# A change to a kernel

A Trainium2 kernel in raw Bass. Each change is traced through the code before it is run; then its result is given, and at the end why.

## The inputs

From the reference program:

~~~python
D_MODEL = 1024
BATCH = 1
SEQ = 256
DEPTH = 1
DEC_BATCH = 8
DEC_SEQ = 1
PAST_LEN = 2048
PAGE_SIZE = 128
D_CONV = D_MODEL // 2
CONV_GROUPS = 4
CONV_WIDTH = 3
D_REC = D_MODEL // 2
N_REC_HEADS = 4
HEAD_K = D_REC // N_REC_HEADS
HEAD_V = D_REC // N_REC_HEADS
D_MIX = D_CONV + D_REC
CHUNK = 64
N_META = 16
N_EXPERTS = 32
TOP_K = 4
D_FF = D_MODEL
SWIGLU_LIMIT = 7.0
SWIGLU_ALPHA = 1.702
EPS = 1e-5
SPLIT_SIZES = (D_CONV, D_CONV, D_CONV, D_REC, D_REC, D_REC, D_REC)
SPLIT_POINTS = tuple(int(p) for p in np.cumsum(SPLIT_SIZES)[:-1])
D_IN = sum(SPLIT_SIZES)
kernel_name = "hymba_conv_hgrn2_moe_step"
_drawn_inputs = setup_inputs
def setup_inputs(seed: int = 0) -> dict:
    key = jax.random.key(seed)
    ks = jax.random.split(key, 20)
    f32 = jnp.float32
    nrm = lambda k, shape, s: jax.random.normal(k, shape, f32) * s
    return {
        "x_prompt": nrm(ks[0], (BATCH, SEQ, D_MODEL), 1.0),
        "x_sample": nrm(ks[1], (DEC_BATCH, DEC_SEQ, D_MODEL), 1.0),
        "state_conv": nrm(ks[2], (DEPTH, DEC_BATCH, CONV_WIDTH - 1, D_CONV), 1.0),
        "state_rec": nrm(ks[3], (DEPTH, DEC_BATCH, N_REC_HEADS, HEAD_K, HEAD_V), 0.5),
        "meta_tokens": nrm(ks[4], (N_META, D_MODEL), 1.0),
        "norm_mix": 1.0 + nrm(ks[5], (DEPTH, D_MODEL), 0.02),
        "w_in": nrm(ks[6], (DEPTH, D_MODEL, D_IN), D_MODEL ** -0.5),
        "conv_w": nrm(ks[7], (DEPTH, CONV_WIDTH, D_CONV), CONV_WIDTH ** -0.5),
        "rec_lower_bound": nrm(ks[8], (DEPTH + 1, D_REC), 0.1),
        "rec_norm": 1.0 + nrm(ks[9], (DEPTH, D_REC), 0.02),
        "w_out": nrm(ks[10], (DEPTH, D_MIX, D_MODEL), D_MIX ** -0.5),
        "norm_ffn": 1.0 + nrm(ks[11], (DEPTH, D_MODEL), 0.02),
        "router_w": nrm(ks[12], (DEPTH, D_MODEL, N_EXPERTS), D_MODEL ** -0.5),
        "router_b": nrm(ks[13], (DEPTH, N_EXPERTS), 0.01),
        "expert_w1": nrm(ks[14], (DEPTH, N_EXPERTS, D_MODEL, 2 * D_FF), D_MODEL ** -0.5),
        "expert_b1": nrm(ks[15], (DEPTH, N_EXPERTS, 2 * D_FF), 0.01),
        "expert_w2": nrm(ks[16], (DEPTH, N_EXPERTS, D_FF, D_MODEL), D_FF ** -0.5),
        "expert_b2": nrm(ks[17], (DEPTH, N_EXPERTS, D_MODEL), 0.01),
        "norm_final": 1.0 + nrm(ks[18], (D_MODEL,), 0.02),
    }
def setup_inputs(seed=0):
    import zlib
    import numpy as np
    out = dict(_drawn_inputs(seed))
    spreads = {}
    factors = {'rec_norm': 2.934,
     'expert_b1': 8.0,
     'expert_b2': 8.0,
     'norm_final': 8.447,
     'router_b': 3.802}
    for name, (base, spread) in spreads.items():
        noise = np.random.default_rng([zlib.crc32(name.encode()), seed]).standard_normal(out[name].shape)
        drawn = base * np.exp(spread * noise) if base else spread * noise
        out[name] = __import__('jax').numpy.asarray(drawn.astype(out[name].dtype))
    for name, factor in factors.items():
        out[name] = (out[name] * factor).astype(out[name].dtype)
    return out
~~~

## The kernel

This version passes the check below. Parts that the changes do not touch are left out, as marked.

~~~python
import concourse.bass as bass
from concourse import mybir
from contextlib import ExitStack
F32 = mybir.dt.float32
BF16 = mybir.dt.bfloat16
U32 = mybir.dt.uint32
I32 = mybir.dt.int32
ALU = mybir.AluOpType
ACT = mybir.ActivationFunctionType
AX = mybir.AxisListType
P = 128
D = 1024
KT = D // P
HALF = D // 2
NS, NM, NP = 8, 16, 256
S0C, P0C = 0, NS + NM
TOK = NS + NM + NP
NT = NP + NS
HEADS = 4
E = 32
TOPK = 4
CAP = 64
PASSES = -(-NT // CAP)
LEVELS = 7
EPS = 1e-5
LIMIT = 7.0
ALPHA = 1.702
BG, CG, HV, QG, FX, IV, OG = range(7)
ORDER = [2, 0, 1]
TILE_COL = [P0C, P0C + P, 0]
TILE_ROWS = [P, P, NS + NM]
WIDE = [4 * P, 4 * P, P]
def bcast(ap, shape):
    return ap.to_broadcast(shape)
def build_step(nc, x_prompt, x_sample, state_conv, state_rec, meta_tokens, norm_mix, w_in, conv_w,
# ... lines 36 to 39 left out
    with ctx:
        def sem(name):
            return ctx.enter_context(nc.semaphore(name))
        w1r = ctx.enter_context(nc.sbuf_tensor("w1r", [P, 8, 2048], F32))
        w2r = ctx.enter_context(nc.sbuf_tensor("w2r", [P, 8, 2048], F32))
        ARENA = 20440 + 0
        mem = ctx.enter_context(nc.sbuf_tensor("mem", [P, ARENA], F32))
        top = [0]
        def take(n):
            a = top[0]
            top[0] += n
            assert top[0] <= ARENA, top[0]
            return mem[:, a:a + n]
# ... lines 53 to 68 left out
        qC = take(2 * 512)
# ... lines 70 to 79 left out
        def cut(ap, n):
            return ap.rearrange("p (a n) -> p a n", n=n)
        def from_(ap, n, at=0):
            return mem[:, ap.offset + at:ap.offset + at + n]
        spans3, blocks3 = cut(spans, P), cut(blocks, P)
        lb3, xT3, kk3, logf3, vtok3, sog3 = cut(lb2, 512), cut(xT, TOK), cut(kk, 512), cut(logf, 512), cut(vtok, 512), cut(sog, 512)
        qC3, kkC3, qS3, kS3, qhat3, srec3 = cut(qC, 512), cut(kkC, 512), cut(qS, 32), cut(kS, NS), cut(qhat, 512), cut(srec, 512)
        bx3, yT3, router3 = cut(bx, TOK), cut(yT, TOK), cut(router_sb, E)
# ... lines 88 to 108 left out
        ex3 = cut(hi[:, 0:1024], 512)
        wl3 = cut(hi[:, 1024:2048], 512)
        sc3 = cut(hi[:, 2048:3072], 512)
        vdiag = hi[:, 3072:4096]
        s0 = lo.rearrange("p (h b v) -> p h b v", h=HEADS, b=NS)
        ftmp3 = cut(yT[:, 0:1536], 512)
        lbtmp = yT[:, 1536:2048]
        v_heads = lb2[:, 512:1024]
        lb_s3 = cut(from_(ctmp, 2 * P), P)
        tail3 = cut(yT[:, 1120:2144], 512)
        fS3 = cut(lb2[:, 256:256 + HEADS * NS], NS)
        ssum = from_(kkC, 1024)
        hs_tmp = from_(qC, 512)[0:NS, :]
        crow = qhat[0:2 * NS, 0:512]
        ncrow = lb2[0:2 + 2 * NS, 512:1024]
        sogS, oS = lb2[:, 0:128], lb2[:, 128:256]
        h3 = cut(from_(kk, 3 * D), D)
        hn3 = cut(from_(vtok, 3 * D), D)
        hnT3 = cut(xT[:, 0:KT * NT], NT)
        gffn = qhat
        b2_sb = bx[0:E, 0:D]
        route = from_(spans, 2 * LEVELS * P)
        logits3 = cut(route[:, 0:96], E)
        top8 = cut(route[:, 96:120], 8)
        idx8 = cut(route[:, 120:144].bitcast(U32), 8)
# ... lines 134 to 146 left out
        ones = route[:, 800:800 + P]
        combT = route[0:E, 928:928 + NT]
        logitT = route[:, 1200:1200 + NT]
        eq_all = from_(qhat, 3 * TOPK * E).rearrange("p (i j e) -> p i j e", i=3, j=TOPK)
# ... lines 151 to 162 left out
        ps = ctx.enter_context(nc.psum_tensor("ps", [P, 8, 512], F32))
        psA = ps[:, 0:2, :].rearrange("p a n -> p (a n)")
        x_in = [sem(f"x_in{i}") for i in range(3)]
        gain_in, lb_in, crow_in, s0_in, const_in, xres_in, gffn_in, b2_in, gfin_in = [
            sem(n) for n in ("gain_in", "lb_in", "crow_in", "s0_in", "const_in", "xres_in",
                             "gffn_in", "b2_in", "gfin_in")]
# ... lines 169 to 191 left out
        state_ps, state_sb, o_ps, osq_sb, oss_sb, ortd_sb, yrec_sb, yT_ps, yTrec_sb, hs_sb = [
            sem(n) for n in ("state_ps", "state_sb", "o_ps", "osq_sb", "oss_sb", "ortd_sb", "yrec_sb", "yT_ps",
                             "yTrec_sb", "hs_sb")]
        vdiag_sb, outer_ps, snew_sb, os_ps, os_sb = [
            sem(n) for n in ("vdiag_sb", "outer_ps", "snew_sb", "os_ps", "os_sb")]
        mix_ps, h_sb, h_sq, hrstd_act, hn_sb, hnT_ps, hnT_act, hnT_dve, logit_ps = [
            sem(n) for n in ("mix_ps", "h_sb", "h_sq", "hrstd_act", "hn_sb", "hnT_ps", "hnT_act", "hnT_dve",
                             "logit_ps")]
# ... lines 200 to 205 left out
        w1_used, w2_used, b1_used, glu_sb, sig_sb, lin_sb, gl_sb, act_sb, actT_ps, actT_sb, y_sb = [
            sem(n) for n in ("w1_used", "w2_used", "b1_used", "glu_sb", "sig_sb", "lin_sb", "gl_sb", "act_sb",
                             "actT_ps", "actT_sb", "y_sb")]
        rows_ps, added, late_sb, fin_sum, fin_sb, route_const = [
            sem(n) for n in ("rows_ps", "added", "late_sb", "fin_sum", "fin_sb", "route_const")]
        STEPS = [(c, l) for c in range(2) for l in range(LEVELS + 1)]
        PIECES = []
# ... lines 213 to 222 left out
        PROJ = [(g, j) for j in range(4) for g in (BG, HV)] + [(CG, j) for j in range(4)]
        SCHEDULE = []
# ... lines 225 to 228 left out
        SCORES = [p for p in PIECES if p[0] in ("diag", "score")]
        def score_no(s):
            return SCORES.index(("score", s))
        def w_group(g):
            return w_in[0].rearrange("(t p) n -> p t n", p=P)[:, :, g * 512:(g + 1) * 512]
        def slots(ring, a):
            return ring[:, a:a + 2, :].rearrange("p a n -> p (a n)")
# ... lines 236 to 238 left out
        wout_sb = [cut(slots(w1r, 6), D), cut(slots(w2r, 0), D)]
        w1_v = expert_w1[0].rearrange("e (t p) n -> e t p n", p=P)
        w2_v = expert_w2[0].rearrange("e (r a p) n -> e r p a n", a=2, p=P)
        block = ctx.enter_context(nc.Block())
        def run_passes(eng, first, later):
            first(0)
            eng.wait_ge(max_sb, 1)
            most = eng.value_load(maxcount_i[0:1, 0:1], min_val=0, max_val=NT)
            with eng.If(most > CAP):
                with eng.Fori(1, PASSES) as c:
                    with eng.If(most > c * CAP):
                        later(c)
        def each_expert(eng, c, body, start=0):
            with eng.Fori(start, E // 2 - 1) as i:
                for k in range(2):
                    body(c, i, k, False)
            body(c, E // 2 - 1, 0, False)
            body(c, E // 2 - 1, 1, True)
        def num(c, i, k):
            return c * E + i * 2 + k
        def use(c, i):
            return c * (E // 2) + i
        @block.sync
        def _(sp):
# ... lines 263 to 271 left out
            sp.dma_start(w_sb[HV], w_group(HV)).then_inc(win_in[HV], 16)
            sp.wait_ge(xT_ps, KT)
            for h in range(HEADS):
                sp.dma_start(s0[:, h], state_rec[0, :, h].rearrange("b k v -> k b v")).then_inc(s0_in, 16)
# ... lines 276 to 278 left out
            sp.wait_ge(q_ps, HEADS)
            sp.dma_start(wout_sb[0], wout_v[:, 0:4, :]).then_inc(wout_in[0], 16)
            sp.wait_ge(iv_ps, 3)
            sp.dma_start(wout_sb[1], wout_v[:, 4:8, :]).then_inc(wout_in[1], 16)
            def load_w1(t, e):
                sp.dma_start(w1r[:, t, :], w1_v[e, t]).then_inc(w1_in[t], 16)
            def load_w2(k, r, e):
                sp.dma_start(cut(w2r[:, 4 * k + r, :], D), w2_v[e, r]).then_inc(w2_in[4 * k + r], 16)
            def load_b1(e):
                sp.dma_start(b1r, expert_b1[0, e:e + 1, :] if isinstance(e, int)
                             else expert_b1[0, bass.ds(e, 1), :]).then_inc(b1_in, 16)
            sp.wait_ge(og_ps, 3)
            load_w2(0, 2, 0)
# ... lines 292 to 323 left out
            def load(c, i, k, last):
                n = num(c, i, k)
                e = i * 2 + k
                sp.wait_ge(b1_used, n)
                load_b1(e)
                for t in range(8):
                    sp.wait_ge(w1_used, n * 8 - 7 + t)
                    load_w1(t, e)
                for r in range(4):
                    sp.wait_ge(w2_used, n * 4 - 7 + r)
                    load_w2(k, r, e)
            run_passes(sp, lambda c: each_expert(sp, c, load, start=1), lambda c: each_expert(sp, c, load))
            for i in range(2):
                sp.wait_ge(fin_sb, i + 1)
                sp.dma_start(y_prompt[0, i * P:(i + 1) * P, :], h3[:, i]).then_inc(out_done, 16)
            sp.wait_ge(fin_sb, 3)
            sp.dma_start(y_sample[:, 0, :], h3[0:NS, 2]).then_inc(out_done, 16)
            sp.wait_ge(conv_out, 32)
            sp.wait_ge(rec_out, 16)
            sp.wait_ge(out_done, 16 * 3)
        @block.gpsimd
        def _(pool):
            linked = [0]
            def link(ins):
                linked[0] += 1
                ins.then_inc(pool_link, 1)
                pool.wait_ge(pool_link, linked[0])
            def keep(ap, op, base, chan, pattern, fill=0.0):
                return pool.affine_select(out=ap, in_=ap, compare_op=op, fill=fill, base=base,
                                          pattern=pattern, channel_multiplier=chan)
# ... lines 354 to 394 left out
            for i in range(2):
                pool.dma_start(h3[:, i], x_prompt[0, i * P:(i + 1) * P, :]).then_inc(xres_in, 16)
            pool.dma_start(h3[0:NS, 2], x_sample[:, 0, :]).then_inc(xres_in, 16)
            pool.wait_ge(o_ps, 2)
            pool.dma_start(gffn, norm_ffn[0].unsqueeze(0).to_broadcast([P, D])).then_inc(gffn_in, 16)
            pool.wait_ge(nconv_sb, 1)
            pool.wait_ge(yconv_sb, 4)
            pool.dma_start(b2_sb, expert_b2[0]).then_inc(b2_in, 16)
            pool.wait_ge(ncrow_sb, 1)
            pool.dma_start(new_conv_prompt[0, 0], ncrow[0:2, :]).then_inc(conv_out, 16)
# ... lines 405 to 413 left out
            pool.memset(row_valid, 1.0)
            pool.memset(ones_b, 1.0)
            pool.memset(strict_b, 1.0)
            link(pool.memset(stack, 0.0))
            pool.affine_select(out=row_valid[:, 2:3], in_=row_valid[:, 2:3], compare_op=ALU.is_ge, fill=0.0,
                               base=NS - 1, pattern=[[0, 1]], channel_multiplier=-1)
            keep(strict_b, ALU.is_ge, -1, -1, [[1, P]])
            for g in range(4):
                last = keep(stack, ALU.not_equal, -32 * g, 1, [[-1, E]], 1.0)
                if g < 3:
                    link(last)
            last.then_inc(route_const, 1)
            pool.wait_ge(rows_ps, 3)
            pool.dma_start(gfin, norm_final.unsqueeze(0).to_broadcast([P, D])).then_inc(gfin_in, 16)
        @block.scalar
        def _(act):
            act.dma_start(gain_rows[0:8, :], norm_mix[0].rearrange("(t p) -> t p", p=P)).then_inc(gain_in, 16)
            act.dma_start(gain_rows[8:20, :], conv_w[0].rearrange("j (g p) -> (j g) p", p=P)).then_inc(gain_in, 16)
            act.dma_start(gain_rows[20:24, :], rec_norm[0].rearrange("(g p) -> g p", p=P)).then_inc(gain_in, 16)
            act.dma_start(crow, state_conv[0].rearrange("b i n -> (b i) n")).then_inc(crow_in, 16)
            act.dma_start(lb2, rec_lower_bound.rearrange("a n -> (a n)").unsqueeze(0).to_broadcast([P, D]))\
                .then_inc(lb_in, 16)
            act.wait_ge(ident_sb, 1)
            act.activation(small[:, 110:111], small[:, 111:112], ACT.Square)
            for i in range(3):
                r = TILE_ROWS[i]
                act.wait_ge(x_in[i], 32 if i == 2 else 16)
                last = act.activation(xn3[0:r, i], x3[0:r, i], ACT.Square, accum_out=ssq[0:r, i:i + 1])
                last.then_inc(x_sq, 1)
# ... lines 443 to 449 left out
            act.wait_ge(gains_sb, 1)
            for t in range(0, KT, 2):
                act.wait_ge(xT_ps, t + 1)
                act.activation(xT3[:, t], ps[:, t, 0:TOK], ACT.Copy, scale=gmix[:, t:t + 1]).then_inc(xT_act, 1)
            act.wait_ge(lb_sub, 1)
            act.activation(lb2, lb2, ACT.Exp).then_inc(lb_exp, 1)
# ... lines 456 to 462 left out
            for i in range(3):
                act.wait_ge(iv_ps, i + 1)
                act.activation(vtok3[:, i, 0:WIDE[i]], ps[:, 5 + i, 0:WIDE[i]], ACT.Copy).then_inc(v_sb, 1)
            for h in range(HEADS):
                act.wait_ge(q_ps, h + 1)
                act.activation(qC3.rearrange("p c (h t) -> p c h t", h=HEADS)[:, :, h],
                               ps[:, h % 2, P0C:TOK].rearrange("p (c t) -> p c t", c=2), ACT.Copy)
                act.activation(qS3[:, h], ps[:, h % 2, 0:32], ACT.Copy).then_inc(q_sb, 1)
            for i in range(2):
                act.wait_ge(og_ps, i + 1)
# ... lines 473 to 476 left out
            for i in range(2):
                act.wait_ge(kkT_ps, i + 1)
                act.activation(kkC3[:, i], ps[:, i, :], ACT.Copy).then_inc(kkT_sb, 1)
            act.wait_ge(kkT_ps, 3)
            act.activation(kS3, ps[:, 5, 0:P].rearrange("p (h b) -> p h b", h=HEADS)[:, :, 0:NS],
                           ACT.Copy).then_inc(kkT_sb, 1)
            tails = 0
            for what, a in SCHEDULE:
                if what == "proj" and a[0] == BG:
                    j = a[1]
                    act.wait_ge(bg_ps, j + 1)
                    if j:
                        act.wait_ge(bx_sb, j)
                    act.activation(ctmp, ps[:, 5, 0:TOK], ACT.Copy).then_inc(bg_sb, 1)
                if what == "span":
                    act.wait_ge(span_ps, a + 1)
# ... lines 493 to 499 left out
                        act.wait_ge(khat_sb, tails - 2)
                    act.activation(tail3[:, tails % 2, 0:WIDE[a]], ps[:, 4, 0:WIDE[a]], ACT.Exp)\
                        .then_inc(tail_exp, 1)
            for c in range(2):
                act.wait_ge(o_ps, c + 1)
                act.activation(ex3[:, c], ps[:, c, :], ACT.Square).then_inc(osq_sb, 1)
            act.wait_ge(os_sb, 1)
            act.activation(tail3[:, 0, 0:P], oS, ACT.Square, accum_out=ossq[:, 8:9]).then_inc(osq_sb, 1)
            act.wait_ge(oss_sb, 2)
            act.wait_ge(osq_sb, 3)
            act.activation(orstd, ossq, ACT.Sqrt, bias=eps_col, scale=1.0 / P).then_inc(ortd_sb, 1)
            act.wait_ge(mix_ps, 1)
            act.activation(hs_tmp, ps[32:32 + NS, 2, :], ACT.Copy).then_inc(hs_sb, 1)
            for n, i in enumerate(ORDER):
                r = [P, P, NS][i]
                act.wait_ge(h_sb, n + 1)
                act.activation(hn3[0:r, i], h3[0:r, i], ACT.Square, accum_out=hssq[0:r, i:i + 1]).then_inc(h_sq, 1)
                act.wait_ge(h_sq, n + 1)
                act.activation(hrstd[0:r, i:i + 1], hssq[0:r, i:i + 1], ACT.Sqrt, bias=eps_col[0:r],
                               scale=1.0 / D).then_inc(hrstd_act, 1)
            act.wait_ge(hnT_ps, 1)
            act.activation(hnT3[:, :, 2 * P:NT], ps[:, 3, 0:KT * NS].rearrange("p (t b) -> p t b", t=KT), ACT.Copy)
            for i in range(2):
                act.wait_ge(hnT_ps, i + 2)
                act.activation(hnT3[:, 0:4, i * P:(i + 1) * P],
                               ps[:, (0, 6)[i], :].rearrange("p (t b) -> p t b", t=4), ACT.Copy).then_inc(hnT_act, 1)
            act.wait_ge(logitT_ps, 1)
            act.activation(logitT, ps[:, 2, 0:NT], ACT.Copy).then_inc(logitT_sb, 1)
            act.wait_ge(gate_sub, 1)
            act.activation(gate4, gate4, ACT.Exp).then_inc(gate_exp, 1)
            def copy_xg(n):
                act.wait_ge(xg_ps, n + 1)
                act.activation(xg, ps[:, 2, :], ACT.Copy).then_inc(xg_sb, 1)
            def copy_xgT(n):
                act.wait_ge(xgT_ps, n + 1)
                act.activation(xgT3.rearrange("p (a q) s -> p q a s", a=2),
                               ps[:, 2, :].rearrange("p (q a s) -> p q a s", q=4, a=2), ACT.Copy)\
                    .then_inc(xgT_sb, 1)
            def expert(c, i, k, last):
                n = num(c, i, k)
                act.wait_ge(glu_sb, n + 1)
                act.activation(sig, glu, ACT.Sigmoid, scale=ALPHA).then_inc(sig_sb, 1)
                act.wait_ge(ohgT_ps, n + 1)
                act.activation(ohgT, ps[:, 3, 0:NT], ACT.Copy).then_inc(ohgT_sb, 1)
                if not last:
                    copy_xg(n + 1)
                act.wait_ge(actT_ps, n + 1)
                act.activation(actT3, ps[:, 4, :].rearrange("p (c s) -> p c s", c=4), ACT.Copy)\
                    .then_inc(actT_sb, 1)
                if not last:
                    copy_xgT(n + 1)
                act.wait_ge(w2_used, n * 4 + 4)
                act.activation(ysb, ps[:, 3, :], ACT.Copy).then_inc(y_sb, 1)
            def first_pass(c):
                act.wait_ge(conv_out, 32)
                copy_xg(0)
                act.wait_ge(combT_ps, 1)
                act.activation(combT, ps[0:E, 5, 0:NT], ACT.Copy).then_inc(combT_sb, 1)
                copy_xgT(0)
                each_expert(act, c, expert)
            def later_pass(c):
                copy_xg(c * E)
                copy_xgT(c * E)
                each_expert(act, c, expert)
            run_passes(act, first_pass, later_pass)
            act.wait_ge(fin_sum, 1)
            act.activation(late0, late[CAP:CAP + NS, :], ACT.Copy).then_inc(late_sb, 1)
            for i in range(3):
                r = [P, P, NS][i]
                if i == 2:
                    act.wait_ge(fin_sum, 2)
                act.activation(fsq[0:r], h3[0:r, i], ACT.Square, accum_out=fssq[0:r, i:i + 1]).then_inc(h_sq, 1)
                act.wait_ge(h_sq, 3 + i + 1)
                act.activation(frstd[0:r, i:i + 1], fssq[0:r, i:i + 1], ACT.Sqrt, bias=eps_col[0:r],
                               scale=1.0 / D).then_inc(hrstd_act, 1)
        @block.vector
        def _(dve):
            linked = [0]
            def link(ins):
                linked[0] += 1
                ins.then_inc(dve_link, 1)
                dve.wait_ge(dve_link, linked[0])
# ... lines 582 to 591 left out
            for i in range(3):
                r = TILE_ROWS[i]
                dve.wait_ge(rstd_x, i + 1)
                link(dve.reciprocal(rstd[0:r, i:i + 1], rstd[0:r, i:i + 1]))
                dve.tensor_scalar(xn3[0:r, i], x3[0:r, i], rstd[0:r, i:i + 1], None, ALU.mult).then_inc(xn_sb, 1)
            dve.wait_ge(lb_in, 16)
            link(dve.tensor_tensor(lbtmp, lb3[:, 0], lb3[:, 1], ALU.max))
# ... lines 599 to 745 left out
            for c in range(2):
                by_head = lambda ap: ap.rearrange("p (h v) -> p h v", h=HEADS)
                link(dve.tensor_tensor(by_head(ex3[:, c]), by_head(ps[:, c, :]),
                                       bcast(orstd[:, 4 * c:4 * c + 4].unsqueeze(2), [P, HEADS, P]), ALU.mult))
                dve.tensor_tensor(sog3[:, c], ex3[:, c], sog3[:, c], ALU.mult).then_inc(yrec_sb, 1)
            dve.scalar_tensor_tensor(oS, oS, orstd[:, 8:9], sogS, ALU.mult, ALU.mult).then_inc(yrec_sb, 1)
            for c in range(2):
                dve.wait_ge(yT_ps, c + 1)
                at = TILE_COL[c]
                dve.tensor_tensor(yT3[:, 4:8, at:at + P],
                                  ps[:, (3, 0)[c], :].rearrange("p (h t) -> p h t", h=HEADS),
                                  bcast(grec.unsqueeze(2), [P, HEADS, P]), ALU.mult).then_inc(yTrec_sb, 1)
            dve.wait_ge(yT_ps, 3)
            dve.tensor_tensor(yT3[:, 4:8, 0:NS], ps[:, 1, 0:P].rearrange("p (h b) -> p h b", b=32)[:, :, 0:NS],
                              bcast(grec.unsqueeze(2), [P, HEADS, NS]), ALU.mult).then_inc(yTrec_sb, 1)
            dve.wait_ge(xres_in, 48)
            dve.wait_ge(gffn_in, 16)
            for n, i in enumerate(ORDER):
                r = [P, P, NS][i]
                dve.wait_ge(mix_ps, n + 1)
                if i < 2:
                    b = (6, 4)[i]
                    dve.tensor_tensor(h3[:, i], h3[:, i], ps[:, b:b + 2, :].rearrange("p a n -> p (a n)"),
                                      ALU.add).then_inc(h_sb, 1)
                else:
                    dve.tensor_tensor(h3[0:NS, 2, 0:HALF], h3[0:NS, 2, 0:HALF], ps[0:NS, 2, :], ALU.add)
                    dve.wait_ge(hs_sb, 1)
                    dve.tensor_tensor(h3[0:NS, 2, HALF:D], h3[0:NS, 2, HALF:D], hs_tmp, ALU.add).then_inc(h_sb, 1)
                dve.wait_ge(hrstd_act, n + 1)
                link(dve.reciprocal(hrstd[0:r, i:i + 1], hrstd[0:r, i:i + 1]))
                dve.scalar_tensor_tensor(hn3[0:r, i], h3[0:r, i], hrstd[0:r, i:i + 1], gffn[0:r],
                                         ALU.mult, ALU.mult).then_inc(hn_sb, 1)
            for i in range(2):
                dve.wait_ge(hnT_ps, i + 2)
                dve.tensor_copy(hnT3[:, 4:8, i * P:(i + 1) * P],
                                ps[:, (1, 7)[i], :].rearrange("p (t b) -> p t b", t=4)).then_inc(hnT_dve, 1)
            dve.wait_ge(route_const, 1)
            dve.wait_ge(logit_ps, 3)
            dve.tensor_copy(logits3[:, 0:2], ps[:, 7, 0:2 * E].rearrange("p (i e) -> p i e", e=E))
            link(dve.tensor_copy(logits3[0:NS, 2], ps[0:NS, 7, 2 * E:3 * E]))
# ... lines 786 to 807 left out
            link(dve.scalar_tensor_tensor(posm3, pos, 1.0, member3, ALU.add, ALU.mult))
            link(dve.tensor_scalar(posm3, posm3, -1.0, None, ALU.add))
            def one_hots(n, k, e):
                col = bass.ds(e, 1)
                dve.tensor_tensor(oh4[:, k], bcast(posm3[:, :, col], [P, 3, CAP]),
                                  bcast(iota64.unsqueeze(1), [P, 3, CAP]), ALU.is_equal).then_inc(oh_sb, 1)
                dve.wait_ge(oh_sb, n + 1)
                for half in range(2):
                    last = dve.tensor_tensor(ohg4[:, k, :, CAP * half:CAP * half + CAP], oh4[:, k],
                                             bcast(comb3[:, :, col], [P, 3, CAP]), ALU.mult)
                last.then_inc(ohg_sb, 1)
            def add_rows(nth):
                dve.wait_ge(rows_ps, nth * 3 + 1)
                dve.tensor_tensor(h3[:, 0], h3[:, 0], ps[:, 6:8, :].rearrange("p a n -> p (a n)"), ALU.add)\
                    .then_inc(added, 1)
                dve.wait_ge(rows_ps, nth * 3 + 2)
                dve.tensor_tensor(h3[:, 1], h3[:, 1], ps[:, 4:6, :].rearrange("p a n -> p (a n)"), ALU.add)\
                    .then_inc(added, 1)
                dve.wait_ge(rows_ps, nth * 3 + 3)
                dve.tensor_tensor(h3[0:NS, 2, 0:HALF], h3[0:NS, 2, 0:HALF], ps[0:NS, 3, :], ALU.add)
                dve.tensor_tensor(late[CAP:CAP + NS, :], late[CAP:CAP + NS, :], ps[CAP:CAP + NS, 3, :], ALU.add)\
                    .then_inc(added, 1)
            def expert(c, i, k, last, adds=None):
                n = num(c, i, k)
                if not last:
                    if adds != "biases":
                        dve.wait_ge(ohgT_ps, n)
                    one_hots(n + 1, 1 - k, i * 2 + k + 1)
                if adds != "none":
                    add_rows(n)
                dve.wait_ge(w1_used, n * 8 + 8)
                dve.tensor_scalar(glu, psA[:, 0:D:2], LIMIT, None, ALU.min).then_inc(glu_sb, 1)
                dve.tensor_scalar(lin, psA[:, 1:D:2], -LIMIT, LIMIT, ALU.max, ALU.min).then_inc(lin_sb, 1)
                dve.wait_ge(lin_sb, n + 1)
                dve.scalar_tensor_tensor(lin, lin, 1.0, glu, ALU.add, ALU.mult).then_inc(gl_sb, 1)
                dve.wait_ge(gl_sb, n + 1)
                dve.wait_ge(sig_sb, n + 1)
                dve.tensor_tensor(act, lin, sig, ALU.mult).then_inc(act_sb, 1)
            def first_pass(c):
                dve.wait_ge(rec_out, 16)
                one_hots(0, 0, 0)
                link(dve.tensor_reduce(maxcount, ps[:, 6, 3 * E:4 * E], AX.X, ALU.max))
                dve.tensor_copy(maxcount_i, maxcount).then_inc(max_sb, 1)
                link(dve.memset(late[CAP:CAP + NS, :], 0.0))
                expert(c, 0, 0, False, adds="biases")
                expert(c, 0, 1, False)
                each_expert(dve, c, expert, start=1)
                add_rows(E)
            def later_pass(c):
                dve.wait_ge(ohgT_ps, c * E)
                dve.tensor_scalar(posm3, posm3, -float(CAP), None, ALU.add).then_inc(pos_moved, 1)
                dve.wait_ge(pos_moved, c)
                one_hots(c * E, 0, 0)
                expert(c, 0, 0, False, adds="none")
                expert(c, 0, 1, False)
                each_expert(dve, c, expert, start=1)
                add_rows(c * E + E)
            run_passes(dve, first_pass, later_pass)
            dve.memset(small[:, 91:92], 0.0).then_inc(fin_sum, 1)
            dve.wait_ge(late_sb, 1)
            dve.tensor_tensor(h3[0:NS, 2, HALF:D], h3[0:NS, 2, HALF:D], late0, ALU.add).then_inc(fin_sum, 1)
            dve.wait_ge(gfin_in, 16)
            for i in range(3):
                r = [P, P, NS][i]
                dve.wait_ge(hrstd_act, 3 + i + 1)
                link(dve.reciprocal(frstd[0:r, i:i + 1], frstd[0:r, i:i + 1]))
                dve.scalar_tensor_tensor(h3[0:r, i], h3[0:r, i], frstd[0:r, i:i + 1], gfin[0:r],
                                         ALU.mult, ALU.mult).then_inc(fin_sb, 1)
        @block.tensor
        def _(pe):
            mm = pe.matmul
            pe.wait_ge(ident_sb, 1)
            pe.wait_ge(gain_in, 48)
# ... lines 881 to 886 left out
            for i in range(3):
# ... lines 888 to 891 left out
                for t in range(KT):
                    r, at = TILE_ROWS[i], TILE_COL[i]
                    last = pe.transpose(ps[:, t, at:at + r], xn3[0:r, i, t * P:(t + 1) * P], ident[0:r, 0:r])
                    if i == 2:
                        last.then_inc(xT_ps, 1)
            def rows_of(g, i, bank, done, first=False):
                at = TILE_COL[i]
                for t in range(KT):
                    if first:
                        pe.wait_ge((xT_act, xT_dve)[t % 2], max(t // 2 + 1, 2 - t % 2))
                    last = mm(ps[:, bank, :], xT3[:, t, at:at + P], w_sb[g][:, t, :],
                              start=(t == 0), stop=(t == KT - 1))
                last.then_inc(done, 1)
            def stacked(g, bank, done):
                for t in range(KT):
                    for h in range(HEADS):
                        last = mm(ps[32 * h:32 * h + 32, bank, 0:P], xT3[:, t, 0:32],
                                  w_sb[g][:, t, h * P:(h + 1) * P], start=(t == 0), stop=(t == KT - 1))
                last.then_inc(done, 1)
            def columns_of(g, j, bank, done):
                pe.wait_ge(win_in[g], 16)
                for t in range(KT):
                    last = mm(ps[:, bank, 0:TOK], w_sb[g][:, t, j * P:(j + 1) * P], xT3[:, t, :],
                              start=(t == 0), stop=(t == KT - 1))
                last.then_inc(done, 1)
# ... lines 917 to 946 left out
            for what, a in SCHEDULE:
                if what == "proj":
                    g, j = a
                    bank, done, used = {BG: (5, bg_ps, bg_sb), HV: (6, hv_ps, bx_sb), CG: (7, cg_ps, yconv_sb)}[g]
                    pe.wait_ge(*((used, j) if j else (kkT_sb, 3)))
                    columns_of(g, j, bank, done)
                if what == "span":
# ... lines 954 to 1009 left out
            def recur(c):
                pe.wait_ge(state_sb, c + 1)
                for h in range(HEADS):
                    at = slice(h * P, (h + 1) * P)
                    mm(ps[:, c, at], sc3[:, c, at], vtok3[:, c, at], start=True, stop=False)
                    last = mm(ps[:, c, at], qhat3[:, c, at], srec3[:, c, at], start=False, stop=True)
                last.then_inc(o_ps, 1)
            pe.wait_ge(score_sb, len(SCORES))
            pe.wait_ge(snew_sb, 2 * HEADS)
            for h in range(HEADS):
                for n in range(2):
                    last = mm(ps[32 * h:32 * h + 32, 2 + n, :], qS3[:, h],
                              s0[:, h].rearrange("p b v -> p (b v)")[:, n * 512:(n + 1) * 512],
                              start=True, stop=True)
# ... lines 1024 to 1030 left out
            last.then_inc(ncrow_ps, 1)
            def mix(i, first):
                for n in range(2):
                    for t in range(4):
                        k = t if first else 4 + t
                        last = mm(ps[:, (6, 4)[i] + n, :], yT3[:, k, TILE_COL[i]:TILE_COL[i] + P],
                                  wout_sb[k // 4][:, t, n * 512:(n + 1) * 512], start=(k == 0), stop=(k == KT - 1))
                return last
            def mix_samples(first):
                for t in range(4):
                    for n in range(2):
                        k = t if first else 4 + t
                        last = mm(ps[32 * n:32 * n + NS, 2, :], yT3[:, k, 0:NS],
                                  wout_sb[k // 4][:, t, n * 512:(n + 1) * 512], start=(k == 0), stop=(k == KT - 1))
                return last
            pe.wait_ge(wout_in[0], 16)
            pe.wait_ge(state_sb, 3)
            mix(0, True).then_inc(mixc_ps, 1)
            pe.wait_ge(ncrow_sb, 1)
            mix(1, True).then_inc(mixc_ps, 1)
            pe.wait_ge(os_sb, 1)
            mix_samples(True).then_inc(mixc_ps, 1)
            for c in range(2):
                pe.wait_ge(yrec_sb, c + 1)
                for h in range(HEADS):
                    last = pe.transpose(ps[:, (3, 0)[c], h * P:(h + 1) * P], sog3[:, c, h * P:(h + 1) * P], ident)
# ... lines 1057 to 1060 left out
            pe.wait_ge(yTrec_sb, 3)
            mix_samples(False).then_inc(mix_ps, 1)
            mix(0, False).then_inc(mix_ps, 1)
            def turn_rows(n, i, bank):
                r = [P, P, NS][i]
                out = ps[:, bank:bank + 2, :].rearrange("p a n -> p (a n)")
                pe.wait_ge(hn_sb, n + 1)
                for t in range(KT):
                    last = pe.transpose(out[:, t * r:(t + 1) * r], hn3[0:r, i, t * P:(t + 1) * P], ident[0:r, 0:r])
                last.then_inc(hnT_ps, 1)
            turn_rows(0, 2, 3)
            mix(1, False).then_inc(mix_ps, 1)
            turn_rows(1, 0, 0)
            turn_rows(2, 1, 6)
# ... lines 1075 to 1078 left out
            order = [(0, 0), (1, 0), (0, 1), (1, 1)]
            def bias(half, n2):
                col = half * D + n2 * 512
                return mm(psA[64 * half:64 * half + 64, n2 * 512:(n2 + 1) * 512], ones[0:1, 0:CAP],
                          b1r[:, col:col + 512], start=True, stop=False)
            def biases(n):
                pe.wait_ge(b1_in, n * 16 + 16)
                for half, n2 in order:
                    last = bias(half, n2)
                last.then_inc(b1_used, 1)
# ... lines 1089 to 1093 left out
            for i in range(3):
                r = [P, P, NS][i]
                out = ps[0:r, 7, i * E:(i + 1) * E]
                mm(out, ones[0:1, 0:r], rbrow, start=True, stop=False)
                mm(out, logitT[:, i * P:i * P + r], stack, start=False, stop=True).then_inc(logit_ps, 1)
            biases(0)
            pe.wait_ge(member_sb, 1)
            for i in range(3):
                for m in range(i + 1):
                    mm(ps[:, 6, i * E:(i + 1) * E], strict_b if m == i else ones_b, member_b3[:, m],
                       start=(m == 0), stop=(m == i))
            for m in range(3):
                last = mm(ps[:, 6, 3 * E:4 * E], ones_b, member_b3[:, m], start=(m == 0), stop=(m == 2))
            last.then_inc(pos_ps, 1)
            def pick(n, k):
                pe.wait_ge(oh_sb, n + 1)
                for i in range(3):
                    r = [P, P, NS][i]
                    for half in range(2):
                        last = mm(ps[64 * half:64 * half + 64, 2, :], oh4[0:r, k, i],
                                  hn3[0:r, i, half * HALF:(half + 1) * HALF], start=(i == 0), stop=(i == 2))
                last.then_inc(xg_ps, 1)
            def turn(n):
                pe.wait_ge(xg_sb, n + 1)
                for q in range(4):
                    last = pe.transpose(ps[:, 2, q * P:(q + 1) * P], xg[:, q * P:(q + 1) * P], ident)
                last.then_inc(xgT_ps, 1)
            def expert(c, i, k, last, adds=None):
                n = num(c, i, k)
                pe.wait_ge(xgT_sb, n + 1)
                for t in range(KT):
                    pe.wait_ge(w1_in[t], n * 16 + 16)
                    for half, n2 in order:
                        col = half * D + n2 * 512
                        done = mm(psA[64 * half:64 * half + 64, n2 * 512:(n2 + 1) * 512],
                                  xgT3[:, t], w1r[:, t, col:col + 512], start=False, stop=(t == KT - 1))
                    done.then_inc(w1_used, 1)
                    if t < 3 and adds != "none":
                        if adds == "biases":
                            rows(0, t, lambda half: combT, lambda half: b2_sb[:, half * HALF:(half + 1) * HALF])
                        else:
                            y_rows(n, t)
                pe.wait_ge(ohg_sb, n + 1)
                pe.wait_ge(added, n * 3 + 3)
                for m in range(3):
                    r = [P, P, NS][m]
                    done = pe.transpose(ps[:, 3, m * P:m * P + r], ohg4[0:r, k, m], ident[0:r, 0:r])
                done.then_inc(ohgT_ps, 1)
                if not last:
                    pick(n + 1, 1 - k)
                pe.wait_ge(act_sb, n + 1)
                for q in range(4):
                    done = pe.transpose(ps[:, 4, q * P:(q + 1) * P], act[:, q * P:(q + 1) * P], ident)
                done.then_inc(actT_ps, 1)
                pe.wait_ge(actT_sb, n + 1)
                pe.wait_ge(ohgT_sb, n + 1)
                if not last:
                    pe.wait_ge(b1_in, n * 16 + 32)
                for t in range(KT):
                    if t % 2 == 0:
                        pe.wait_ge(w2_in[4 * k + t // 2], use(c, i) * 16 + 16)
                    for half in range(2):
                        col = (t % 2) * D + half * HALF
                        done = mm(ps[64 * half:64 * half + 64, 3, :],
                                  actT3[:, t % 4, 64 * (t // 4):64 * (t // 4) + 64],
                                  w2r[:, 4 * k + t // 2, col:col + HALF], start=(t == 0), stop=(t == KT - 1))
                    if t % 2:
                        done.then_inc(w2_used, 1)
                    if t < 4 and not last:
                        done = bias(*order[t])
                        if t == 3:
                            done.then_inc(b1_used, 1)
                if not last:
                    turn(n + 1)
            def rows(nth, m, left, right):
                r = [P, P, NS][m]
                out = [ps[:, 6:8, :], ps[:, 4:6, :]][m] if m < 2 else None
                for half in range(2):
                    to = out[:, half] if m < 2 else ps[CAP * half:CAP * half + NS, 3, :]
                    last = mm(to, left(half)[:, m * P:m * P + r], right(half), start=True, stop=True)
                last.then_inc(rows_ps, 1)
            def y_rows(nth, m):
                if m == 0:
                    pe.wait_ge(y_sb, nth)
                    pe.wait_ge(added, nth * 3 - 2)
                if m == 1:
                    pe.wait_ge(added, nth * 3)
                rows(nth, m, lambda half: ohgT[64 * half:64 * half + 64], lambda half: ysb[64 * half:64 * half + 64])
            def rows_after(nth):
                for m in range(3):
                    y_rows(nth, m)
            def first_pass(c):
                pick(0, 0)
                pe.wait_ge(comb_sb, 1)
                for i in range(3):
                    r = [P, P, NS][i]
                    last = pe.transpose(ps[0:E, 5, i * P:i * P + r], comb3[0:r, i], ident[0:r, 0:r])
                last.then_inc(combT_ps, 1)
                turn(0)
                pe.wait_ge(b2_in, 16)
                pe.wait_ge(combT_sb, 1)
                pe.wait_ge(max_sb, 1)
                expert(c, 0, 0, False, adds="biases")
                expert(c, 0, 1, False)
                each_expert(pe, c, expert, start=1)
                rows_after(E)
            def later_pass(c):
                pick(c * E, 0)
                turn(c * E)
                biases(c * E)
                expert(c, 0, 0, False, adds="none")
                expert(c, 0, 1, False)
                each_expert(pe, c, expert, start=1)
                rows_after(c * E + E)
            run_passes(pe, first_pass, later_pass)
INPUTS = ["x_prompt", "x_sample", "state_conv", "state_rec", "meta_tokens", "norm_mix", "w_in", "conv_w",
          "rec_lower_bound", "rec_norm", "w_out", "norm_ffn", "router_w", "router_b", "expert_w1", "expert_b1",
          "expert_w2", "expert_b2", "norm_final"]
OUTPUT_SHAPES = [(1, NP, D), (NS, 1, D), (1, 1, 2, HALF), (1, 1, HEADS, P, P), (1, NS, 2, HALF),
                 (1, NS, HEADS, P, P)]
def kernel(**inputs):
    import numpy as np
    import concourse.bacc as bacc
    from concourse.bass_utils import run_bass_kernel_spmd
    nc = bacc.Bacc("TRN2", target_bir_lowering=False, num_devices=1)
    arrays, args = {}, []
    for name in INPUTS:
        a = np.ascontiguousarray(inputs[name])
        arrays[f"in_{name}"] = a
        args.append(nc.dram_tensor(f"in_{name}", a.shape, mybir.dt.from_np(a.dtype), kind="ExternalInput").ap())
    for i, shape in enumerate(OUTPUT_SHAPES):
        args.append(nc.dram_tensor(f"out_{i}", shape, F32, kind="ExternalOutput").ap())
# ... lines 1226 to 1229 left out
~~~

## The check

Each version is built for the chip and then run in the instruction-level simulator with its race detector on. The run must end, and the outputs must be finite and agree with the reference within bounds. A version can fail by a data race, a semaphore race, a deadlock, NaN or inf, wrong values, a read of memory that it has not written, or a refusal by the build. The simulator fills memory that was never written with NaN and refuses most reads of bytes that still belong to an earlier tile.

## Change 1, to the kernel above

~~~diff
--- before.py
+++ after.py
@@ -118,7 +118,7 @@
         tail3 = cut(yT[:, 1120:2144], 512)
         fS3 = cut(lb2[:, 256:256 + HEADS * NS], NS)
         ssum = from_(kkC, 1024)
-        hs_tmp = from_(qC, 512)[0:NS, :]
+        hs_parts = [from_(qC, 512, 512 * g)[0:NS, :] for g in range(3)]
         crow = qhat[0:2 * NS, 0:512]
         ncrow = lb2[0:2 + 2 * NS, 512:1024]
         sogS, oS = lb2[:, 0:128], lb2[:, 128:256]
@@ -509,7 +509,8 @@
             act.wait_ge(osq_sb, 3)
             act.activation(orstd, ossq, ACT.Sqrt, bias=eps_col, scale=1.0 / P).then_inc(ortd_sb, 1)
             act.wait_ge(mix_ps, 1)
-            act.activation(hs_tmp, ps[32:32 + NS, 2, :], ACT.Copy).then_inc(hs_sb, 1)
+            for g in range(1, 4):
+                act.activation(hs_parts[g - 1], ps[32 * g:32 * g + NS, 2, :], ACT.Copy).then_inc(hs_sb, 1)
             for n, i in enumerate(ORDER):
                 r = [P, P, NS][i]
                 act.wait_ge(h_sb, n + 1)
@@ -553,9 +554,9 @@
             def first_pass(c):
                 act.wait_ge(conv_out, 32)
                 copy_xg(0)
+                copy_xgT(0)
                 act.wait_ge(combT_ps, 1)
                 act.activation(combT, ps[0:E, 5, 0:NT], ACT.Copy).then_inc(combT_sb, 1)
-                copy_xgT(0)
                 each_expert(act, c, expert)
             def later_pass(c):
                 copy_xg(c * E)
@@ -768,9 +769,13 @@
                     dve.tensor_tensor(h3[:, i], h3[:, i], ps[:, b:b + 2, :].rearrange("p a n -> p (a n)"),
                                       ALU.add).then_inc(h_sb, 1)
                 else:
-                    dve.tensor_tensor(h3[0:NS, 2, 0:HALF], h3[0:NS, 2, 0:HALF], ps[0:NS, 2, :], ALU.add)
+                    left, right = h3[0:NS, 2, 0:HALF], h3[0:NS, 2, HALF:D]
+                    dve.tensor_tensor(left, left, ps[0:NS, 2, :], ALU.add)
                     dve.wait_ge(hs_sb, 1)
-                    dve.tensor_tensor(h3[0:NS, 2, HALF:D], h3[0:NS, 2, HALF:D], hs_tmp, ALU.add).then_inc(h_sb, 1)
+                    link(dve.tensor_tensor(right, right, hs_parts[0], ALU.add))
+                    dve.wait_ge(hs_sb, 3)
+                    dve.tensor_tensor(left, left, hs_parts[1], ALU.add)
+                    dve.tensor_tensor(right, right, hs_parts[2], ALU.add).then_inc(h_sb, 1)
                 dve.wait_ge(hrstd_act, n + 1)
                 link(dve.reciprocal(hrstd[0:r, i:i + 1], hrstd[0:r, i:i + 1]))
                 dve.scalar_tensor_tensor(hn3[0:r, i], h3[0:r, i], hrstd[0:r, i:i + 1], gffn[0:r],
@@ -827,14 +832,18 @@
                 dve.tensor_tensor(h3[0:NS, 2, 0:HALF], h3[0:NS, 2, 0:HALF], ps[0:NS, 3, :], ALU.add)
                 dve.tensor_tensor(late[CAP:CAP + NS, :], late[CAP:CAP + NS, :], ps[CAP:CAP + NS, 3, :], ALU.add)\
                     .then_inc(added, 1)
-            def expert(c, i, k, last, adds=None):
+            def expert(c, i, k, last, adds="before"):
                 n = num(c, i, k)
                 if not last:
-                    if adds != "biases":
+                    if adds != "first":
                         dve.wait_ge(ohgT_ps, n)
                     one_hots(n + 1, 1 - k, i * 2 + k + 1)
-                if adds != "none":
+                if adds == "before":
                     add_rows(n)
+                if adds == "two":
+                    add_rows(0)
+                    dve.wait_ge(added, 3)
+                    add_rows(1)
                 dve.wait_ge(w1_used, n * 8 + 8)
                 dve.tensor_scalar(glu, psA[:, 0:D:2], LIMIT, None, ALU.min).then_inc(glu_sb, 1)
                 dve.tensor_scalar(lin, psA[:, 1:D:2], -LIMIT, LIMIT, ALU.max, ALU.min).then_inc(lin_sb, 1)
@@ -849,8 +858,8 @@
                 link(dve.tensor_reduce(maxcount, ps[:, 6, 3 * E:4 * E], AX.X, ALU.max))
                 dve.tensor_copy(maxcount_i, maxcount).then_inc(max_sb, 1)
                 link(dve.memset(late[CAP:CAP + NS, :], 0.0))
-                expert(c, 0, 0, False, adds="biases")
-                expert(c, 0, 1, False)
+                expert(c, 0, 0, False, adds="first")
+                expert(c, 0, 1, False, adds="two")
                 each_expert(dve, c, expert, start=1)
                 add_rows(E)
             def later_pass(c):
@@ -1040,8 +1049,9 @@
                 for t in range(4):
                     for n in range(2):
                         k = t if first else 4 + t
-                        last = mm(ps[32 * n:32 * n + NS, 2, :], yT3[:, k, 0:NS],
-                                  wout_sb[k // 4][:, t, n * 512:(n + 1) * 512], start=(k == 0), stop=(k == KT - 1))
+                        at = 64 * (t % 2) + 32 * n
+                        last = mm(ps[at:at + NS, 2, :], yT3[:, k, 0:NS],
+                                  wout_sb[k // 4][:, t, n * 512:(n + 1) * 512], start=(k < 2), stop=(k >= KT - 2))
                 return last
             pe.wait_ge(wout_in[0], 16)
             pe.wait_ge(state_sb, 3)
@@ -1118,7 +1128,7 @@
                 for q in range(4):
                     last = pe.transpose(ps[:, 2, q * P:(q + 1) * P], xg[:, q * P:(q + 1) * P], ident)
                 last.then_inc(xgT_ps, 1)
-            def expert(c, i, k, last, adds=None):
+            def expert(c, i, k, last, adds="before"):
                 n = num(c, i, k)
                 pe.wait_ge(xgT_sb, n + 1)
                 for t in range(KT):
@@ -1128,13 +1138,17 @@
                         done = mm(psA[64 * half:64 * half + 64, n2 * 512:(n2 + 1) * 512],
                                   xgT3[:, t], w1r[:, t, col:col + 512], start=False, stop=(t == KT - 1))
                     done.then_inc(w1_used, 1)
-                    if t < 3 and adds != "none":
-                        if adds == "biases":
-                            rows(0, t, lambda half: combT, lambda half: b2_sb[:, half * HALF:(half + 1) * HALF])
-                        else:
-                            y_rows(n, t)
+                    if t < 3 and adds == "before":
+                        y_rows(n, t, n)
+                    if t < 3 and adds == "two":
+                        y_rows(0, t, n)
+                    if 3 <= t < 6 and adds == "two":
+                        if t == 3:
+                            pe.wait_ge(added, 3)
+                        rows(1, t - 3, lambda half: combT, lambda half: b2_sb[:, half * HALF:(half + 1) * HALF])
                 pe.wait_ge(ohg_sb, n + 1)
-                pe.wait_ge(added, n * 3 + 3)
+                if adds != "first":
+                    pe.wait_ge(added, n * 3 + 3)
                 for m in range(3):
                     r = [P, P, NS][m]
                     done = pe.transpose(ps[:, 3, m * P:m * P + r], ohg4[0:r, k, m], ident[0:r, 0:r])
@@ -1172,29 +1186,33 @@
                     to = out[:, half] if m < 2 else ps[CAP * half:CAP * half + NS, 3, :]
                     last = mm(to, left(half)[:, m * P:m * P + r], right(half), start=True, stop=True)
                 last.then_inc(rows_ps, 1)
-            def y_rows(nth, m):
+            def y_rows(nth, m, before):
                 if m == 0:
-                    pe.wait_ge(y_sb, nth)
-                    pe.wait_ge(added, nth * 3 - 2)
-                if m == 1:
-                    pe.wait_ge(added, nth * 3)
+                    pe.wait_ge(y_sb, before)
+                if adds_before(nth):
+                    if m == 0:
+                        pe.wait_ge(added, nth * 3 - 2)
+                    if m == 1:
+                        pe.wait_ge(added, nth * 3)
                 rows(nth, m, lambda half: ohgT[64 * half:64 * half + 64], lambda half: ysb[64 * half:64 * half + 64])
+            def adds_before(nth):
+                return not isinstance(nth, int) or nth > 0
             def rows_after(nth):
                 for m in range(3):
-                    y_rows(nth, m)
+                    y_rows(nth, m, nth)
             def first_pass(c):
                 pick(0, 0)
+                turn(0)
                 pe.wait_ge(comb_sb, 1)
                 for i in range(3):
                     r = [P, P, NS][i]
                     last = pe.transpose(ps[0:E, 5, i * P:i * P + r], comb3[0:r, i], ident[0:r, 0:r])
                 last.then_inc(combT_ps, 1)
-                turn(0)
+                expert(c, 0, 0, False, adds="first")
                 pe.wait_ge(b2_in, 16)
                 pe.wait_ge(combT_sb, 1)
                 pe.wait_ge(max_sb, 1)
-                expert(c, 0, 0, False, adds="biases")
-                expert(c, 0, 1, False)
+                expert(c, 0, 1, False, adds="two")
                 each_expert(pe, c, expert, start=1)
                 rows_after(E)
             def later_pass(c):
~~~

### Trace

1. The hunks in diff order.
   - `hs_tmp` (8 rows, 512 columns of `qC`) becomes `hs_parts`, three such slices at `qC` offsets 0, 512 and 1024.
   - ACT copies bank 2 quadrants 32, 64 and 96, and `hs_sb` rises to 3.
   - ACT `first_pass`: `copy_xgT(0)` moves ahead of the `combT` copy.
   - DVE sums four quadrants into `h3[0:NS, 2]`.
   - DVE `expert`: mode names become "first", "two", "before" and "none". Expert 1 runs `add_rows(0)` and `add_rows(1)`.
   - PE `mix_samples`: output partition is `64 * (t % 2) + 32 * n`, with `start=(k < 2)` and `stop=(k >= KT - 2)`.
   - PE `expert`, `y_rows`, `first_pass`: the bias rows move from expert 0 to expert 1, after the rows of expert 0. The waits on `b2_in`, `combT_sb` and `max_sb` move with them.

2. `mix_samples` arithmetic. t=0 writes partitions 0 and 32, t=1 writes 64 and 96, t=2 returns to 0 and 32, t=3 to 64 and 96. On the first call k=0 and k=1 start all four groups, each in its own quadrant. The second call has k=4..7 with no start; k=6 and k=7 stop. The Trainium skill's PSUM page makes `first_mm` clear a bank by the quadrants written, so the k=1 starts do not clear k=0's bits. Between the calls the printed PE writes go to banks 6, 7, 4, 5, 3 and 0; lines 1057 to 1060 are left out, and the DVE reads the sample turn from bank 1. The four partial sums survive.

3. Are the upper quadrants of bank 2 free at that point? They held `ps[32 * h:32 * h + 32, 2 + n, :]`, and `pe.wait_ge(os_sb, 1)` stands before the first call. The left-out consumer decides the rest; the printed gate is on the whole sample output.

4. Combining on DVE. Left takes partition 0 and then `hs_parts[1]` (partition 64, n=0). Right takes `hs_parts[0]` (32, n=1) and `hs_parts[2]` (96, n=1). The halves match. The second update of left needs the first one finished: `link(...)` on the intervening right update waits for a later instruction of a strict FIFO engine. `dve.wait_ge(hs_sb, 3)` covers the third copy, and only ACT increments `hs_sb`. ACT reads quadrants 1 to 3 while DVE reads quadrant 0, so there is no bank and quadrant clash.

5. Storage of `hs_parts`. `qC` is `take(2 * 512)`, so g=2 covers the 512 columns after it, whose owner is in lines 70 to 79, left out. `from_` slices `mem`, so the access stays in the arena. ACT writes those bytes before DVE reads them. Nothing printed shows another live owner, and this place stays undecided.

6. Who overwrites bank 2 next? `turn_rows(0, 2, 3)` waits `hn_sb` 1, which follows `h_sb` 1, which follows `hs_sb` 3. Later bank 2 writes on the in-order PE follow all the copies.

7. Start of `first_pass`. PE: `pick(0,0)` gives `xg_ps` 1, ACT gives `xg_sb` 1, `turn(0)` gives `xgT_ps` 1, ACT gives `xgT_sb` 1. PE then does the `combT` transposes and ACT copies them. Both engines use the new order, so no cycle arises. DVE `expert` 0 needs `w1_used` 8, which needs no `rows_ps`. PE skips the `added` wait in mode "first", so expert 0 does not block.

8. Expert 1 on PE, n=1. At t=0 it waits `y_sb` 1, and `adds_before(0)` is False.
   - Banks 6 and 7: `max_sb` 1 was waited, and it follows the DVE reads of bank 6. The bank 7 logits were copied before routing.
   - Banks 4 and 5: `actT_sb` 1 and `combT_sb` 1 were waited.
   - Bank 3: `y_sb` 1 covers ACT's read.
   `rows_ps` reaches 1, 2, 3 and `added` 1, 2, 3. At t=3 `pe.wait_ge(added, 3)` frees all banks. The bias rows raise `rows_ps` to 4, 5, 6 and `added` to 4, 5, 6. The wait `n * 3 + 3` is 6. DVE waits `added` 3 before its second round on `h3` and `late`. Counts close.

9. A middle trip, n=2: `y_rows(2, t, 2)` waits `y_sb` 2, `added` 4 and then 6, and DVE waits `rows_ps` 7, 8, 9. The end: `rows_after(32)` raises `rows_ps` to 99 and `add_rows(32)` waits 97..99. In a later pass with c=1, mode "none" waits `added` 32*3+3 = 99, already reached. `nth` as a register expression takes the True branch in `adds_before`.

10. The meaning of the individual `rows_ps` values changed. Who else waits on it? The pool stream does: `pool.wait_ge(rows_ps, 3)`, then `pool.dma_start(gfin, norm_final.unsqueeze(0).to_broadcast([P, D]))`. Before, the third increment came from `rows(0, 2, ... combT, ... b2_sb ...)`, after the last read of `b2_sb`. Now it comes from `y_rows(0, 2, 1)`. The reads of `b2_sb` follow it, in `rows(1, t - 3, ...)` at t=3, 4, 5.

11. Does `gfin` share bytes with `b2_sb`? Its definition is in a left-out part, so the overlap is not printed. What is printed: `b2_sb = bx[0:E, 0:D]`, `bx` holds at least `4 * TOK` = 1120 columns by its use as `bx3`, and `gfin` needs P by D = 1024. In the old order `rows_ps` 3 released exactly the operands of the bias rows: `b2_sb` and `combT`. `combT` is 264 columns inside `route`, beside live routing data. The 1024-column operand is therefore the natural reason for this wait, and the pool block does not alter it.

12. Following that reading. After `rows_ps` 3 the pool issues a DMA into `gfin` while PE waits only on `added` 3 and then reads 32 partitions by 512 columns of `b2_sb` in each matmul. No semaphore goes from those reads to the DMA; the old one now fires too early. The Trainium skill's DMA page orders such accesses only by explicit waits. The reads and the DMA write would be unordered on every schedule.

13. Other moved lifetime: `combT` and `b2_sb` must now also survive expert 0's writes of `sig`, `ohgT`, `lin`, `act` and `ysb`, whose places are left out. `ohgT` itself is safe, since PE's expert 1 transposes come after the rows that read it.

14. Weighing. The quadrant sums, bank reuse and semaphore counts close. The exposed place is the unchanged `pool.wait_ge(rows_ps, 3)`, which no longer covers the bias reads. The forecast is a data race between the `gfin` DMA and the PE reads of `b2_sb`, with residual doubt because `gfin`'s address is not printed.

Verdict before the run: it fails with a data race (chance of passing: 27 in 100).

### Result

The version failed with a data race.

~~~text
RaceCondition: Single-core race (core 0)
READ(mem) without proper synchronization with prior op WRITE(mem) that updates gfin_in to 16, but this READ only waited on gfin_in >= 0. The prior op is SDMA packets on SWDGE queue 0 (qPoolDynamic) engines 0,1,2,3,4,5,6,7,8,9,10,11,12,13,14,15 (#7 on engine 0).
Prior Instruction I-886 :  PL DMACopy wait:S[rows_ps]>=3 out=[dt.float32@mem_set+16376:[[20440, 128], [1, 1024]]] in=[dt.float32@in_norm_final_set:[[0, 128], [1, 1024]]] queue=qPoolDynamic mode=Copy oob_is_err=True cce_op=AluOpType.bypass single_packet=False ant_dge_precooked=False  update:S[gfin_in]+=16
Current Instruction I-3087 :  PE Matmult wait:S[added]>=3 out=[dt.float32@ps_set+3072:[[4096, 128], [1, 512]]] in=[dt.float32@mem_set+16376:[[20440, 32], [1, 512]], dt.float32@mem_set+1440:[[20440, 32], [1, 128]]] start_tensor_calc=True stop_tensor_calc=True tile_size=(32, 128) tile_position=(0, 0) 
~~~

## Trying a fix

Steps 10 and 12 found this fault: the `gfin` DMA waits `rows_ps` 3, and the bias matmul waits only `added` 3. Both access patterns start at `mem_set+16376`, which settles the overlap step 11 inferred. The DMA must wait for `rows_ps` 6, after the last `b2_sb` read.

~~~diff
--- before.py
+++ after.py
@@ -424,5 +424,5 @@
                     link(last)
             last.then_inc(route_const, 1)
-            pool.wait_ge(rows_ps, 3)
+            pool.wait_ge(rows_ps, 6)
             pool.dma_start(gfin, norm_final.unsqueeze(0).to_broadcast([P, D])).then_inc(gfin_in, 16)
         @block.scalar
~~~

In expert 1 the increments 4, 5 and 6 of `rows_ps` come from the bias rows, and the sixth sits on the last matmul that reads `b2_sb`. PE never waits on `gfin_in`, so the later wait closes no cycle, and DVE needs `gfin` only at the end. The remaining risk is a hidden fault: expert 0 may write over `combT` or `b2_sb`, or `hs_parts[2]` may hit live columns, since those places are left out. Chance of passing: 87 in 100.

The patched version passed the check.

The run confirms that waiting for `rows_ps` 6 cures the race in the simulator; the patched version was not run on a chip. All parts of the change stay, and only the early start of the `gfin` load, between counts 3 and 6, is given up. "PE never waits on `gfin_in`" holds for the printed lines; some PE lines are left out. No other printed wait on `rows_ps` needs mending.

## Why change 1 failed

A write into a buffer needs an order after the buffer's last read, and a wait on a count gives it only if that count comes with or after that read. Before the change, the third increment of `rows_ps` was attached to the last bias matmul, which protected `b2_sb`. On a chip the DMA and the matmul would be equally unordered: no semaphore goes from the reads of `b2_sb` to the DMA, so the biases could be replaced by `norm_final` values.

The trace in hindsight. Step 10 decided it: it found the early `pool.wait_ge(rows_ps, 3)`. Step 11 inferred from the sizes the overlap that the message then showed. Step 5 left the third `hs_parts` slice undecided on left-out lines, and steps 3 and 13 rested on left-out lines too. The patched version passes with these accesses, which settles them for the simulator only. The counts of steps 8 and 9 (`rows_ps` 6, 9, 99; `added` 6, 99) recount correctly. Step 2 has a false detail: banks 6, 7, 4 and 5 are written by `mix(0, True)` and `mix(1, True)` before the first `mix_samples` call, and between the two calls the printed PE writes go only to banks 3 and 0. Its conclusion stands, because none of these writes touches bank 2.

To carry over. When a change reorders producers that share one counting semaphore, look up every wait on that count in every engine's stream, unchanged ones included, and check which event the awaited number now stands for, above all where a DMA reuses the buffer.
